# A change to a kernel

A Trainium2 kernel in raw Bass. Each change is traced through the code before it is run; then its result is given, and at the end why.

## The inputs

From the reference program:

~~~python
D_MODEL = 1024
BATCH = 1
SEQ = 256
DEPTH = 1
CHUNK = 64
D_MIX = D_MODEL
N_GROUPS = 4
GROUP_W = D_MIX // N_GROUPS
HEAD_DIM = 64
FOX_HEADS = GROUP_W // HEAD_DIM
FOX_DH = HEAD_DIM
Q_BLOCK = 128
FOX_BIAS_INIT = 2.0
GDN_HEADS = GROUP_W // HEAD_DIM
GDN_DK = HEAD_DIM
GDN_DV = HEAD_DIM
GDN_CONV = 4
HG_HEADS = GROUP_W // HEAD_DIM
HG_DK = HEAD_DIM
HG_DV = HEAD_DIM
HG_KW = HG_HEADS * HG_DK
GLA_HEADS = GROUP_W // HEAD_DIM
GLA_DV = HEAD_DIM
GLA_DK = HEAD_DIM // 2
GLA_KW = GLA_HEADS * GLA_DK
GLA_RANK = 16
GLA_NORM = 16.0
LA_BLOCK = 16
D_FF = ((8 * D_MODEL // 3 + 255) // 256) * 256
FFN_CONV = 3
EPS = 1e-6
IN_SIZES = (
    3 * GROUP_W, FOX_HEADS,
    3 * GROUP_W, GDN_HEADS, GDN_HEADS, GROUP_W,
    HG_KW, HG_KW, GROUP_W, GROUP_W,
    2 * GLA_KW, GROUP_W, GLA_RANK, GROUP_W,
)
IN_COLS = sum(IN_SIZES)
A_HEADS = 8
A_HEAD_DIM = 64
A_WIDTH = A_HEADS * A_HEAD_DIM
MOBA_BLOCK = 256
MOBA_TOPK = 3
MOBA_Q_CHUNK = 32
B_HEADS = 8
B_NOPE = 64
B_ROPE = 32
def setup_inputs(seed=0):
    out = dict(first_inputs(seed))
    for name, value in second_inputs(seed + 1).items():
        if name != "x":
            out[name + "_2"] = value
    return out
def setup_inputs(seed=0):
    import zlib
    import numpy as np
    out = dict(_drawn_inputs(seed))
    spreads = {}
    factors = {'fox_b_f': 19.006,
     'gla_b_gk': 4.737,
     'ffn_conv_b': 4.253,
     'mix_norm_g_2': 8.0,
     'q_norm_g_2': 8.0,
     'kv_norm_g_2': 8.0,
     'ffn_norm_g_2': 43.766,
     'final_norm_g_2': 7.497}
    for name, (base, spread) in spreads.items():
        noise = np.random.default_rng([zlib.crc32(name.encode()), seed]).standard_normal(out[name].shape)
        drawn = base * np.exp(spread * noise) if base else spread * noise
        out[name] = jnp.asarray(drawn.astype(out[name].dtype))
    for name, factor in factors.items():
        out[name] = (out[name] * factor).astype(out[name].dtype)
    return out
~~~

## The kernel

This version passes the check below. Parts that the changes do not touch are left out, as marked.

~~~python
import math
import numpy as np
import concourse.bass as bass
from concourse import mybir
F32 = mybir.dt.float32
F16 = mybir.dt.float16
I32 = mybir.dt.int32
U32 = mybir.dt.uint32
ALU = mybir.AluOpType
ACT = mybir.ActivationFunctionType
AX = mybir.AxisListType
DEBUG = ()
S = 256
D = 1024
DFF = 2816
EPS = 1e-6
# ... lines 17 to 22 left out
SLOT = 2048
NSLOTS = 5
AHEAD = 10
FIRST = 8
RELAYED = (2, 4, 6, 8, 10, 12)
W_UP = 64.0
X_UP = 16.0
# ... lines 30 to 45 left out
SECOND_GROUPS = [512] * 7 + [416]
# ... lines 47 to 54 left out
        parts.append(np.ascontiguousarray(a, dtype=np.float32))
# ... lines 56 to 84 left out
CONSTS = constant_block()
NCONST = CONSTS.shape[1]
# ... lines 87 to 100 left out
NROWS = _o
def n_pieces(widths):
    return [(g, half, w) for g, w in enumerate(widths) for half in range(2)]
class Lane:
    def __init__(self, eng, sem):
        self.e = eng
        self.sem = sem
        self.n = 0
        self.past = {}
    def wait(self, *marks):
        for m in marks:
            if m is None:
                continue
            if type(m) is list:
                self.wait(*m)
                continue
            sem, value = m
            if self.past.get(id(sem), 0) < value:
                self.e.wait_ge(sem, value)
                self.past[id(sem)] = value
    def mark(self, ins):
        ins.then_inc(self.sem, 1)
        self.n += 1
        return (self.sem, self.n)
    def now(self):
        return (self.sem, self.n)
class Banks:
    def __init__(self, tensors, pe):
        self.free = [(t, None) for t in tensors]
        self.pe = pe
    def take(self):
        t, m = self.free.pop(0)
        self.pe.wait(m)
        return t
# ... lines 135 to 145 stand in the diff
        if self.issued >= len(self.loads):
            return
        k = self.issued % NSLOTS
        src = self.loads[self.issued]
        self.lane.wait(mark)
        n = src.shape[1]
        self.lane.e.dma_start(self.tensor[:, k * SLOT:k * SLOT + n], src).then_inc(self.sems[k], 16)
        self.issued += 1
# ... lines 154 to 177 stand in the diff
        m = self.A.mark(self.A.e.activation(hi[:, 0:n], ap, ACT.Copy, scale=W_UP))
# ... lines 179 to 185 stand in the diff
        return self.marks[self.taken - 1]
    def give(self, mark):
        self.fill(mark)
class Arena:
    def __init__(self, tensor, size):
        self.t, self.size, self.at = tensor, size, 0
    def take(self, *shape):
        n = int(np.prod(shape))
        assert self.at + n <= self.size, (self.at, n, self.size)
        ap = self.t[:, self.at:self.at + n]
        self.at += n
        if len(shape) == 2:
            return ap.rearrange("p (a b) -> p a b", a=shape[0])
        if len(shape) == 3:
            return ap.rearrange("p (a b c) -> p a b c", a=shape[0], b=shape[1])
        return ap
    def reset(self):
        self.at = 0
def bc(ap, *shape):
    return ap.broadcast_to([ap.shape[0], *shape])
def program(nc, d, out, dbg):
# ... lines 207 to 209 left out
    V = Lane(nc.vector, nc.alloc_semaphore("vector_done"))
    A = Lane(nc.scalar, nc.alloc_semaphore("scalar_done"))
    P = Lane(nc.tensor, nc.alloc_semaphore("tensor_done"))
    G = Lane(nc.gpsimd, nc.alloc_semaphore("gpsimd_done"))
    Y = Lane(nc.sync, nc.alloc_semaphore("sync_done"))
    banks = Banks([nc.alloc_psum_tensor(f"bank{i}", [128, 512], F32) for i in range(8)], P)
    cst = sbuf("cst", NCONST)
    cols = sbuf("cols", NCOLS)
    rows = sbuf("rows", NROWS)
    X = sbuf("X", 2 * D)[:, :].rearrange("p (t n) -> p t n", t=2)
    HT = sbuf("HT", 2 * D)[:, :].rearrange("p (c n) -> p c n", c=8)
    ring_t = sbuf("ring", NSLOTS * SLOT)
    small = sbuf("small", 1024)
    tempo = Arena(small, 1024)
    ARENA = 33920
    arena = Arena(sbuf("arena", ARENA), ARENA)
    def K(name):
        a, n = CONST_AT[name]
        return cst[:, a:a + n]
    def C(name, i=0, n=1):
        a, _ = COL_AT[name]
        return cols[:, a + i:a + i + n]
    def R(name):
        a, n = ROW_AT[name]
        return rows[:, a:a + n]
    ident = K("ident")
# ... lines 236 to 248 stand in the diff
        for n in sizes:
            loads.append(flat[at:at + 128 * n].rearrange("(p n) -> p n", p=128))
            at += 128 * n
    list_loads(d["w_in_t"], [2048] * 3)
    list_loads(d["w_in_n"], [4 * w for _, _, w in n_pieces(FIRST_GROUPS)])
# ... lines 254 to 259 left out
    list_loads(d["w_out2_n"], [2048] * 4)
    list_loads(d["w_query_t"], [2048] * 8)
    list_loads(d["sub_t"], [2048])
    loads.extend(d["expert_u"][q] for q in range(FIRST + AHEAD))
    for q in range(64):
# ... lines 265 to 273 stand in the diff
        if turn[0] % 2:
            A.wait(after)
            if scale is None:
                return A.mark(nc.scalar.copy(dst, src))
            return A.mark(nc.scalar.activation(dst, src, ACT.Copy, scale=scale))
        V.wait(after)
        if scale is None:
            return V.mark(nc.vector.tensor_copy(dst, src))
        return V.mark(nc.vector.tensor_scalar(dst, src, scale, None, ALU.mult))
    def v(ins):
        return V.mark(ins)
    def a(ins):
        return A.mark(ins)
    nv, na, nt, ng = nc.vector, nc.scalar, nc.tensor, nc.gpsimd
    def power_mhalf(ap, after):
        n = ap.shape[-1]
        G.wait(after)
        return G.mark(ng.tensor_tensor(ap, ap, K("half")[:, 0:n], ALU.pow))
    def barrier():
        marks = [lane.now() for lane in (V, A, P, G)]
# ... lines 294 to 350 stand in the diff
        nt.matmul(out_, stat[0], mov[1], start=False, stop=False)
        return nt.matmul(out_, stat[1], mov[0], start=False, stop=stop)
    def project_n(hT, h_marks, widths, sink, chunks=8, per=4, splits=None):
        for g, w in enumerate(widths):
            pieces = []
            for c0 in range(0, chunks, per):
                if splits:
                    h_, l_, m = splits.take()
                    pieces.append(([x_.rearrange("p (c n) -> p c n", n=w) for x_ in (h_, l_)], m))
                else:
                    ap, m = ring.take()
                    pieces.append((ap.rearrange("p (c n) -> p c n", n=w), m))
            for t in range(2):
                b = banks.take()
                P.wait(h_marks)
                ts_ = slice(t * 128, (t + 1) * 128)
                for c in range(chunks):
                    ap, m = pieces[c // per]
                    P.wait(m)
                    st, sp = c == 0, c == chunks - 1
                    if splits:
                        mm = three(b[:, 0:w], [x_[:, c, ts_] for x_ in hT], [x_[:, c % per, :] for x_ in ap], st, sp)
                    else:
                        mm = nt.matmul(b[:, 0:w], hT[:, c, ts_], ap[:, c % per, :], start=st, stop=sp)
                pm = P.mark(mm)
                sink(g, t, b, pm, UN if splits else None)
                if t == 1:
                    for _ in pieces:
                        (splits or ring).give(pm)
                yield
    def products_t(source, n, hT, h_marks, sink):
        for i in range(n):
# ... lines 383 to 385 left out
            P.wait(m, h_marks)
            for k in range(2):
                o_, cols_ = b[:, k * 256:(k + 1) * 256], slice(k * 128, (k + 1) * 128)
# ... lines 389 to 397 left out
    def to_heads_T(srcs, after, dst, rows_n, scale=None):
        marks = []
        for k0 in range(0, len(srcs), 4):
            b = banks.take()
            P.wait(after)
# ... lines 403 to 406 left out
            cm = copy_out(dst[0:rows_n, k0:k0 + n, :],
# ... lines 408 to 412 left out
    def head_rstd(src, n_heads, width, after, mean=True, scale=1.0, sq=None):
        if sq is None:
            sq = arena.take(2, n_heads * width)
        ss = tempo.take(2 * n_heads)
        V.wait(after)
# ... lines 418 to 432 left out
    def out_norm(o, o_mark, gain, dst, gate=None, gate_mark=None):
# ... lines 434 to 447 left out
    def attention(n_heads, qT, kT, vN, scale, o, bias=None, ready=None):
# ... lines 449 to 456 left out
        for h in range(n_heads):
# ... lines 458 to 476 left out
            a(na.activation(sc[k][:, 0:128], sc[k][:, 0:128], ACT.Exp, bias=mx[:, 2 * h:2 * h + 1],
                            accum_out=sums[:, 2 * h:2 * h + 1]))
            em = a(na.activation(sc[k][:, 128:384], sc[k][:, 128:384], ACT.Exp, bias=mx[:, 2 * h + 1:2 * h + 2],
                                 accum_out=sums[:, 2 * h + 1:2 * h + 2]))
# ... lines 481 to 489 left out
            cm = copy_out(pt[k], b[:, 0:384], pm)
# ... lines 491 to 494 left out
            P.wait(cm)
# ... lines 496 to 502 left out
            if j == 3:
                h0 = h - 3
# ... lines 505 to 507 left out
                m = v(nv.tensor_tensor(
                    o[:, :, h0 * 64:h0 * 64 + 256].rearrange("p t (h w) -> p t h w", w=64),
                    ob[:, :].rearrange("p (t h w) -> p t h w", t=2, w=64),
                    rec[:, 2 * h0:2 * h0 + 8].rearrange("p (h t) -> p t h", t=2).unsqueeze(3)
# ... lines 512 to 516 left out
    def by_turns(*gens):
        live = list(gens)
        while live:
            for g in list(live):
                try:
                    next(g)
                except StopIteration:
                    live.remove(g)
                yield
    def run(*gens):
        for _ in by_turns(*gens):
            pass
    def soft_terms(dst, x, after):
        V.wait(after)
        m = v(nv.scalar_tensor_tensor(out=dst, in0=x, scalar=-1.0, in1=x, op0=ALU.mult, op1=ALU.min))
        A.wait(m)
        m = a(na.activation(dst, dst, ACT.Exp))
        A.wait(m)
        return a(na.activation(dst, dst, ACT.Ln, bias=1.0))
    def log_sigmoid(dst, x, after):
# ... lines 537 to 544 stand in the diff
    mixers_at = arena.at
    conv = arena.take(6, 256)
    MIX = HT.rearrange("p c n -> p (c n)").rearrange("p (t n) -> p t n", t=2)
    p1_marks = [None] * 6
    def cols_of(name):
        at = FIRST_AT[name]
        return P1[:, :, at:at + dict(FIRST_COLS)[name]]
    state = {}
    def gdn_conv():
        cm = []
        def sink(piece, b, pm):
            A.wait(pm)
            for k in range(2):
                i, at = 2 * piece + k, k * 256
                am = a(na.activation(conv[:, i, :], b[:, at:at + 256], ACT.Copy, scale=C("gconv", 4 * i + 3)))
            for k in range(2):
                i, at = 2 * piece + k, k * 256
                last = am
                for j in (1, 2, 3):
                    V.wait(pm, last)
                    last = v(nv.scalar_tensor_tensor(out=conv[:, i, j:256], in0=b[:, at:at + 256 - j],
                                                     scalar=C("gconv", 4 * i + 3 - j), in1=conv[:, i, j:256],
                                                     op0=ALU.mult, op1=ALU.add))
            banks.give(b, last)
            cm.append(last)
        yield from products_t(ring, 3, HT, h_marks, sink)
        A.wait(cm[-1])
# ... lines 572 to 592 left out
    first = first_projection()
# ... lines 594 to 596 left out
    def gdn():
# ... lines 598 to 628 left out
        pm = P.mark(mm)
# ... lines 630 to 664 left out
        G.wait(m)
# ... lines 666 to 669 left out
        for j in range(2):
            G.wait(mg)
# ... lines 672 to 674 left out
        for src, dst, mm_ in ((kn, knT, mk), (kb, kbT, mk), (qn, qnT, mq), (qi, qiT, mq)):
# ... lines 676 to 715 left out
        def make_off(t, lev):
            AD, QK, m = tile[t]
            G.wait(m, off_free[t][lev - 2] if lev >= 2 else None)
# ... lines 719 to 801 left out
        for j in range(4):
            t, jj = j // 2, j % 2
            now, nxt = St[j % 2], St[(j + 1) % 2]
# ... lines 805 to 858 left out
    def blocks_T(srcs, after, dst):
        marks = []
        for k0 in range(0, len(srcs), 2):
            b = banks.take()
            P.wait(after)
# ... lines 864 to 868 left out
            cm = copy_out(dst[:, k0:k0 + n, :], b[:, 0:n * 256].rearrange("p (k n) -> p k n", k=n), pm)
# ... lines 870 to 872 left out
    def decayed(nb, qT, kT, t_marks, loga, l_mark, vN, v_mark, hm, done):
# ... lines 874 to 876 left out
        for h in range(4):
            G.wait(t_marks)
# ... lines 879 to 898 left out
        for lev in range(8):
# ... lines 900 to 913 left out
            G.wait(em, q_free[k])
            half = []
# ... lines 916 to 923 left out
            if lev < 7:
                for t in range(2):
                    b = banks.take()
                    P.wait(qm, half)
# ... lines 928 to 936 left out
            else:
                XT = arena.take(4, 128)
                b = banks.take()
                P.wait(qm, half)
# ... lines 941 to 956 left out
        pm = P.mark(mm)
# ... lines 958 to 963 left out
    def hgrn():
# ... lines 965 to 975 left out
        qT, kT = arena.take(2, 256), arena.take(2, 256)
# ... lines 977 to 981 left out
        def done(o, m):
            state["mix2"] = out_norm(o, m, "hgo", MIX[:, :, 512:768], g, gm)
        yield from decayed(2, qT, kT, tm, la, lm, cols_of("hg_i"), p1_marks[2], "hm64", done)
    def gla():
# ... lines 986 to 989 left out
        pm = P.mark(tr)
# ... lines 991 to 1001 left out
        pm = P.mark(mm)
# ... lines 1003 to 1015 left out
        qT, kT = arena.take(1, 256), arena.take(1, 256)
# ... lines 1017 to 1021 left out
        def done(o, m):
            state["mix3"] = out_norm(o, m, "glao", MIX[:, :, 768:1024], g, gm)
        yield from decayed(1, qT, kT, tm, la, lm, cols_of("gla_v"), p1_marks[2], "hm32", done)
    def fox():
        q, k = cols_of("fox_q"), cols_of("fox_k")
        at = FIRST_AT["fox_q"]
# ... lines 1028 to 1031 left out
        qT, kT = arena.take(8, 128), arena.take(8, 128)
# ... lines 1033 to 1041 left out
        cm = []
        for h0 in (0, 2):
# ... lines 1044 to 1058 left out
        yield from attention(4, lambda h: qT[0:64, 2 * h:2 * h + 2, :].rearrange("p t n -> p (t n)"),
                             lambda h: kT[0:64, 2 * h:2 * h + 2, :].rearrange("p t n -> p (t n)"),
                             lambda h, t: cols_of("fox_v")[:, t, h * 64:(h + 1) * 64], 0.125, o,
                             bias=lambda h: crow[0:1, h, :], ready=[tm, cm, p1_marks[4]])
        state["mix0"] = out_norm(o, marks_out[-1], "foxo", MIX[:, :, 0:256])
    s_gk = nc.alloc_semaphore("w_gk_landed")
    def fox_after_projection():
        yield from first
        yield from fox()
    barrier()
    arena.at = mixers_at
    run(gdn(), fox_after_projection())
    barrier()
    arena.at = mixers_at
    run(hgrn(), gla())
    mix_marks = [state["mix0"], state["mix1"], state["mix2"], state["mix3"]]
    def whole_T(src, after, dst, chunks):
        marks = []
        for t in range(2):
            for c0 in range(0, chunks, 4):
                n = min(4, chunks - c0)
                b = banks.take()
                P.wait(after)
                for i in range(n):
                    tr = nt.transpose(b[:, i * 128:(i + 1) * 128], src[:, t, (c0 + i) * 128:(c0 + i + 1) * 128], ident)
                pm = P.mark(tr)
                m = copy_out(dst[:, c0:c0 + n, t * 128:(t + 1) * 128],
                             b[:, 0:n * 128].rearrange("p (c n) -> p c n", c=n), pm)
# ... lines 1087 to 1098 stand in the diff
            A.wait(marks)
            nc.scalar.dma_start(dbg[name], ap).then_inc(s, 16)
            A.wait((s, 16))
# ... lines 1102 to 1122 stand in the diff
        u_ = us[i % 4]
        A.wait(pm, us_free[i % 4], tap_mark)
        for k in range(2):
            blk, at = i + 22 * k, k * 256
            am = a(na.activation(u_[:, k, :], b[:, at:at + 256], ACT.Identity, scale=C("fconv", 3 * blk + 2),
                                 bias=C("fbias", blk)))
        for k in range(2):
            blk, at = i + 22 * k, k * 256
            last = am
            for j in (1, 2):
                V.wait(pm, last)
                last = v(nv.scalar_tensor_tensor(out=u_[:, k, j:256], in0=b[:, at:at + 256 - j],
                                                 scalar=C("fconv", 3 * blk + 2 - j), in1=u_[:, k, j:256],
                                                 op0=ALU.mult, op1=ALU.add))
            if k == 0:
                first = last
        banks.give(b, last)
        A.wait(first)
        sm = a(na.activation(u_[:, 0, :], u_[:, 0, :], ACT.Silu))
        G.wait(sm, last)
# ... lines 1143 to 1174 stand in the diff
    ppos = arena.take(2)
# ... lines 1176 to 1182 stand in the diff
        V.wait(m)
        m = v(nv.tensor_scalar(ang[:, t, :], K("freq"), posf[:, t:t + 1], None, ALU.mult))
    for which, shift in ((0, 0.25), (1, 0.0)):
        V.wait(m)
        m = v(nv.tensor_scalar(kk, ang, 1.0 / TWO_PI, shift, ALU.mult, ALU.add))
        V.wait(m)
        m = v(nv.tensor_scalar(kk, kk, ROUND, None, ALU.add))
        V.wait(m)
        m = v(nv.tensor_scalar(kk, kk, -ROUND, None, ALU.add))
        dst = rot[:, which]
        V.wait(m)
        m = v(nv.scalar_tensor_tensor(out=dst, in0=kk, scalar=-PI_A, in1=ang, op0=ALU.mult, op1=ALU.add))
        for part in (PI_B, PI_C):
            V.wait(m)
            m = v(nv.scalar_tensor_tensor(out=dst, in0=kk, scalar=-part, in1=dst, op0=ALU.mult, op1=ALU.add))
        if which == 0:
            V.wait(m)
            m = v(nv.tensor_scalar(dst, dst, math.pi / 2, None, ALU.add))
        V.wait(m)
        m = v(nv.tensor_scalar(dst, dst, 3.1415925, -3.1415925, ALU.min, ALU.max))
# ... lines 1203 to 1209 stand in the diff
        g += second_at[0]
        w = SECOND_GROUPS[g]
        m = copy_out(P2[:, t, g * 512:g * 512 + w], b[:, 0:w], pm, un)
        banks.give(b, m)
        p2_marks.append(m)
    def rope(t, buf, n_heads, stride, at, half, f0, after):
        x = buf[:, t, :].rearrange("p (h w) -> p h w", w=stride)
        x1 = x[:, :, at:at + half]
        x2 = x[:, :, at + half:at + 2 * half]
        c_ = cos[:, t, f0:f0 + half].unsqueeze(1).broadcast_to([128, n_heads, half])
        s_ = sin[:, t, f0:f0 + half].unsqueeze(1).broadcast_to([128, n_heads, half])
        tmp = [rtmp[i][:, 0:n_heads * half].rearrange("p (h w) -> p h w", w=half) for i in range(4)]
        V.wait(after, rot_mark)
        v(nv.tensor_tensor(tmp[0], x1, c_, ALU.mult))
        v(nv.tensor_tensor(tmp[1], x2, s_, ALU.mult))
        v(nv.tensor_tensor(tmp[2], x2, c_, ALU.mult))
        m = v(nv.tensor_tensor(tmp[3], x1, s_, ALU.mult))
        V.wait(m)
        v(nv.tensor_tensor(x1, tmp[0], tmp[1], ALU.subtract))
        m = v(nv.tensor_tensor(x2, tmp[2], tmp[3], ALU.add))
        V.wait(m)
        return m
# ... lines 1232 to 1239 stand in the diff
    second_at[0] = 4
    second = project_n(HT, h_marks, SECOND_GROUPS[4:], sink2)
    def moba():
        m = [rope(t, P2[:, :, 0:1024], 16, 64, 0, 32, 0, p2_marks[0:4]) for t in range(2)]
        qT, kT = arena.take(16, 128), arena.take(16, 128)
        q, k = P2[:, :, 0:512], P2[:, :, 512:1024]
        tm = to_heads_T([q[:, t, h * 64:(h + 1) * 64] for h in range(8) for t in range(2)], m, qT, 64)
# ... lines 1247 to 1249 left out
        yield from attention(8, lambda h: qT[0:64, 2 * h:2 * h + 2, :].rearrange("p t n -> p (t n)"),
# ... lines 1251 to 1254 left out
    def latent():
# ... lines 1256 to 1258 left out
        qT, kT = arena.take(16, 128), arena.take(16, 128)
        wq = qT.rearrange("p k n -> p (k n)")[:, 0:1536]
        wkv = kT.rearrange("p k n -> p (k n)")[:, 0:1024]
        s_lat = nc.alloc_semaphore("latent_weights_landed")
# ... lines 1263 to 1270 left out
        cm = []
# ... lines 1272 to 1290 left out
        for t in range(2):
            for g0, gw in ((0, 384), (384, 384)):
                b = banks.take()
                P.wait(cm, wqm)
# ... lines 1295 to 1302 left out
        for t in range(2):
            for g0 in (0, 512):
                b = banks.take()
                P.wait(cm, wkm)
# ... lines 1307 to 1313 left out
        for t in range(2):
# ... lines 1315 to 1317 left out
            G.wait(m, kvm)
# ... lines 1319 to 1334 left out
    run(moba(), latent(), second)
    dump("ya", YA, state["ya"])
    dump("yb", YB, state["yb"])
# ... lines 1338 to 1340 left out
    barrier()
    yT = HT
    m = whole_T(YA, state["ya"], yT[:, 0:4, :], 4) + whole_T(YB, state["yb"], yT[:, 4:8, :], 4)
    merged = gates[:, :, 0:1024]
    mm_marks = []
    def sink_a(g, t, b, pm, un):
# ... lines 1347 to 1350 left out
        mm_marks.append(m_)
    def sink_b(g, t, b, pm, un):
        V.wait(pm, gm)
        ap = gates[:, t, 1024 + g * 512:1024 + (g + 1) * 512]
        m_ = v(nv.tensor_tensor(ap, ap, b[:, :], ALU.mult))
        banks.give(b, m_)
        V.wait(m_, mm_marks)
        dst = gates[:, t, g * 512:(g + 1) * 512]
# ... lines 1359 to 1374 stand in the diff
    Wh = [arena.take(256).bitcast(F16).rearrange("p (j n) -> p j n", j=2) for _ in range(2)]
    Wl = [arena.take(256).bitcast(F16).rearrange("p (j n) -> p j n", j=2) for _ in range(2)]
# ... lines 1377 to 1384 stand in the diff
    Vh, Vl = ([arena.take(1024).bitcast(F16) for _ in range(2)] for _ in range(2))
    first_E_at = arena.at
    Uh, Ul = ([arena.take(1024).bitcast(F16) for _ in range(2)] for _ in range(2))
    arena.at = first_E_at
    first_E = [arena.take(2, 256) for _ in range(FIRST)]
# ... lines 1390 to 1395 stand in the diff
    eq2 = cst[:, at0 + 2048:at0 + 2304].bitcast(F16).rearrange("p (t n) -> p t n", t=16)
    oh2 = [small[:, 512 * k:512 * (k + 1)].bitcast(F16).rearrange("p (s t n) -> p s t n", s=2, t=16)
           for k in range(2)]
    for k in range(6):
        at = topk_at + 1024 * k
        oh1.append(arena.t[:, at:at + 1024].bitcast(F16).rearrange("p (t n) -> p t n", t=16))
# ... lines 1402 to 1421 stand in the diff
        q_marks.append(m_)
    run(products_t(splits, 8, (xh, xl), x_split, query_sink))
    barrier()
    arena.at = after_q
    ap, skm = ring.take()
# ... lines 1427 to 1434 left out
    cand = qT[:, 0:8, :]
# ... lines 1436 to 1441 left out
    assert arena.at <= first_E_at and first_E_at + 512 * FIRST <= ARENA - 256
# ... lines 1443 to 1457 left out
    def top16(values, val, ix, spare):
        first = [v(nv.max(val[i][:, 0:8], values[i])) for i in range(2)]
        second = []
        for i in range(2):
            V.wait(first[i])
# ... lines 1463 to 1465 left out
        for i in range(2):
            V.wait(second[i])
            second[i] = v(nv.max(val[i][:, 8:16], spare[i]))
        for i in range(2):
            V.wait(second[i])
# ... lines 1471 to 1477 left out
    def choose(t):
        tv = top[t].rearrange("p (h s) k -> p h s k", s=2)
        cm = []
        for h in range(8):
# ... lines 1482 to 1484 left out
            G.wait(m, s_marks, chosen_marks[0])
# ... lines 1486 to 1491 left out
        for h in range(0, 8, 2):
            V.wait(cm[h + 1])
# ... lines 1494 to 1514 left out
        for s_ in range(2):
# ... lines 1516 to 1551 left out
    def weigh(Q, s, relay=False):
# ... lines 1553 to 1556 left out
        if relay:
            G.wait(slot_marks[s // 8], oh_free[k], iota_mark, oh_ready[0])
# ... lines 1559 to 1595 left out
    def gelu(q, b, um, scale):
        e = E_of(q)
        A.wait(um, w_marks.get(q - AHEAD) if q >= FIRST + AHEAD else None)
# ... lines 1599 to 1621 left out
    run(choose(1), name_slots(0), look_ahead(range(6, 12), 2))
    run(name_slots(1), weigh(0, 0, True), weigh(0, 1, True), look_ahead(range(12, 14), 2))
    oh_ready[0] = [lane.now() for lane in (V, A, P, G)]
    run(all_of(*(by_turns(*(weigh(0, s, s in RELAYED) for s in range(n, min(n + 3, 16)))) for n in range(2, 16, 3))),
        look_ahead(range(14, FIRST + AHEAD), 6))
    barrier()
    acc = [banks.take() for _ in range(4)]
    u_free, v_free, wb_free = [None, None], [None, None], [None, None]
    u_split, v_split, w_split = {}, {}, {}
    def split(ap, mark, hi, lo, free):
        A.wait(mark, free)
        m_ = a(na.activation(hi, ap, ACT.Copy, scale=W_UP))
        V.wait(m_, free)
        return v(nv.scalar_tensor_tensor(out=lo, in0=ap, scalar=W_UP, in1=hi, op0=ALU.mult, op1=ALU.subtract))
    def prepare(n):
        k = n % 2
        ap, m_ = ring.take()
        v_split[n] = split(ap, m_, Vh[k], Vl[k], v_free[k])
        ring.give(v_split[n])
        if FIRST <= n < 64 - AHEAD:
            ap, m_ = ring.take()
            u_split[n] = split(ap, m_, Uh[k], Ul[k], u_free[k] or [w_marks[i] for i in range(FIRST)])
            ring.give(u_split[n])
        e = E_of(n)
        Q = n // 16
        G.wait(e_marks[n], gw_marks[Q % 2])
        m_ = G.mark(ng.tensor_tensor(e, e, GW[Q % 2][:, 2 * (n % 16):2 * (n % 16) + 2, :], ALU.mult))
        A.wait(m_, wb_free[k])
# ... lines 1650 to 1655 stand in the diff
        Q = q // 16
        turns = {14: (14, 15), 15: ()}.get(q % 16, (q % 16,)) if Q < 3 else ()
        weighing = [weigh(Q + 1, s) for s in turns]
        for w_ in weighing:
# ... lines 1660 to 1665 stand in the diff
            w_h = Uh[k].rearrange("p (j c n) -> p j c n", j=2, c=8)
            w_l = Ul[k].rearrange("p (j c n) -> p j c n", j=2, c=8)
            for j in range(2):
                o_ = b[:, j * 256:(j + 1) * 256]
                for c in range(8):
                    nt.matmul(o_, w_h[:, j, c, :], xh[:, c, :], start=(c == 0), stop=False)
                    nt.matmul(o_, w_h[:, j, c, :], xl[:, c, :], start=False, stop=False)
                    mm = nt.matmul(o_, w_l[:, j, c, :], xh[:, c, :], start=False, stop=(c == 7))
            um = P.mark(mm)
            u_free[k] = um
            e_marks[q + AHEAD] = gelu(q + AHEAD, b, um, 1.0 / (W_UP * X_UP))
# ... lines 1677 to 1723 stand in the diff
    Y.wait((s_out, 32))
def lay_n(w, widths, per=4):
    chunks = w.shape[0] // 128
    v = w.reshape(chunks, 128, -1)
    flat, at = [], 0
    for g in widths:
        for c0 in range(0, chunks, per):
            flat.append(v[c0:c0 + per, :, at:at + g].transpose(1, 0, 2).ravel())
        at += g
    return np.concatenate(flat)
def kernel(**inputs):
# ... lines 1735 to 1741 left out
    at, part = 0, {}
# ... lines 1743 to 1763 left out
    arrays = {
# ... lines 1765 to 1767 left out
        "rows": np.tile(row[None, :], (128, 1)),
# ... lines 1769 to 1785 left out
        "final_g": np.tile(x["final_norm_g_2"][None, :], (128, 1)),
# ... lines 1787 to 1798 left out
~~~

## The check

Each version is built for the chip and then run in the instruction-level simulator with its race detector on. The run must end, and the outputs must be finite and agree with the reference within bounds. A version can fail by a data race, a semaphore race, a deadlock, NaN or inf, wrong values, a read of memory that it has not written, or a refusal by the build. The simulator fills memory that was never written with NaN and refuses most reads of bytes that still belong to an earlier tile.

## Change 1, to the kernel above

~~~diff
--- before.py
+++ after.py
@@ -135,11 +135,12 @@
     def give(self, t, m):
         self.free.append((t, m))
 class Ring:
-    def __init__(self, lane, tensor, sems, loads):
+    def __init__(self, lane, tensor, sems, loads, after):
         self.lane, self.tensor, self.sems, self.loads = lane, tensor, sems, loads
         self.issued = 0
         self.taken = 0
-        self.freed = 0
+        self.held, self.released = [], {}
+        self.lane.wait(after)
         for _ in range(NSLOTS):
             self.issue(None)
     def issue(self, mark):
@@ -154,24 +155,29 @@
     def take(self):
         i = self.taken
         self.taken += 1
+        self.held.append(i)
         k = i % NSLOTS
         n = self.loads[i].shape[1]
         return self.tensor[:, k * SLOT:k * SLOT + n], (self.sems[k], 16 * (i // NSLOTS + 1))
-    def give(self, mark):
-        self.freed += 1
-        self.issue(mark)
+    def give(self, mark, i=None):
+        i = self.held[0] if i is None else i
+        self.held.remove(i)
+        self.released[i] = mark
+        while self.issued - NSLOTS in self.released:
+            self.issue(self.released.pop(self.issued - NSLOTS))
 class Splits:
-    def __init__(self, ring, A, V, bufs, count):
+    def __init__(self, ring, A, V, bufs, count, first, free=None):
         self.ring, self.A, self.V, self.bufs = ring, A, V, bufs
         self.count, self.filled, self.taken = count, 0, 0
         self.marks = []
-        for _ in bufs:
-            self.fill(None)
+        for _ in range(first):
+            self.fill(free)
     def fill(self, free):
         if self.filled >= self.count:
             return
         hi, lo = self.bufs[self.filled % len(self.bufs)]
         self.filled += 1
+        i = self.ring.taken
         ap, landed = self.ring.take()
         n = ap.shape[1]
         self.A.wait(landed, free)
@@ -179,7 +185,7 @@
         self.V.wait(m, free)
         m = self.V.mark(self.V.e.scalar_tensor_tensor(out=lo[:, 0:n], in0=ap, scalar=W_UP, in1=hi[:, 0:n],
                                                       op0=ALU.mult, op1=ALU.subtract))
-        self.ring.give(m)
+        self.ring.give(m, i)
         self.marks.append((hi[:, 0:n], lo[:, 0:n], m))
     def take(self):
         self.taken += 1
@@ -236,13 +242,18 @@
     ones = K("ones")
     s_in = nc.alloc_semaphore("inputs_landed")
     s_x = nc.alloc_semaphore("x_landed")
-    xin = d["x"].rearrange("b (t p) n -> p (b t) n", p=128)
-    nc.scalar.dma_start(X[:, :, :], xin).then_inc(s_x, 16)
-    nc.scalar.dma_start(cst[:, :], d["consts"]).then_inc(s_in, 16)
+    s_rest = nc.alloc_semaphore("rest_landed")
+    s_x1 = nc.alloc_semaphore("second_tile_landed")
+    for t, s_ in ((0, s_x), (1, s_x1)):
+        nc.scalar.dma_start(X[:, t, :], d["x"][0, t * 128:(t + 1) * 128, :]).then_inc(s_, 16)
+    nc.scalar.dma_start(cst[:, 0:576], d["consts"][:, 0:576]).then_inc(s_in, 16)
     nc.scalar.dma_start(cols[:, :], d["cols"]).then_inc(s_in, 16)
-    nc.scalar.dma_start(rows[:, :], d["rows"]).then_inc(s_in, 16)
-    in_mark = (s_in, 48)
-    x_mark = (s_x, 16)
+    A.wait((s_in, 32))
+    nc.scalar.dma_start(cst[:, 576:NCONST], d["consts"][:, 576:NCONST]).then_inc(s_rest, 16)
+    nc.scalar.dma_start(rows[:, :], d["rows"]).then_inc(s_rest, 16)
+    in_mark = (s_in, 32)
+    rest_mark = (s_rest, 32)
+    x_marks = [[(s_x, 16)] * 2, [(s_x1, 16)] * 2]
     loads = []
     def list_loads(flat, sizes):
         at = 0
@@ -265,9 +276,9 @@
         loads.append(d["expert_v"][q])
         if FIRST <= q < 64 - AHEAD:
             loads.append(d["expert_u"][q + AHEAD])
-    ring = Ring(Y, ring_t, [nc.alloc_semaphore(f"slot{i}_landed") for i in range(NSLOTS)], loads)
+    ring = Ring(Y, ring_t, [nc.alloc_semaphore(f"slot{i}_landed") for i in range(NSLOTS)], loads, x_marks)
     for lane in (V, A, P, G):
-        lane.wait(in_mark, x_mark)
+        lane.wait(in_mark)
     turn = [0]
     def copy_out(dst, src, after, scale=None):
         turn[0] += 1
@@ -294,57 +305,74 @@
         for lane in (V, A, P, G):
             lane.wait(*marks)
         return marks
-    def norm_to_T(src, src_mark, gain, dst):
-        ss = tempo.take(2)
-        junk = arena.take(2, D)
-        xs = arena.take(2, D)
-        for t in range(2):
-            A.wait(src_mark)
-            m = a(na.activation(junk[:, t, :], src[:, t, :], ACT.Square, accum_out=ss[:, t:t + 1]))
-        V.wait(m)
-        m = v(nv.tensor_scalar(ss, ss, 1.0 / D, EPS, ALU.mult, ALU.add))
-        m = power_mhalf(ss, m)
-        V.wait(m)
-        marks = []
-        for t in range(2):
-            m = v(nv.tensor_scalar(xs[:, t, :], src[:, t, :], ss[:, t:t + 1], None, ALU.mult))
+    def norm_to_T(src, marks, gain, dst, xs, between=None):
+        ss = tempo.take(4)
+        got = []
+        def square(t):
+            for hf in range(2):
+                A.wait(marks[t][hf])
+                hs_ = slice(hf * 512, (hf + 1) * 512)
+                m = a(na.activation(xs[:, t, hs_], src[:, t, hs_], ACT.Square,
+                                    accum_out=ss[:, 2 * t + hf:2 * t + hf + 1]))
+            return m
+        def scaled(t, m):
+            s_ = ss[:, 2 * t:2 * t + 1]
+            V.wait(m)
+            m = v(nv.tensor_tensor(s_, s_, ss[:, 2 * t + 1:2 * t + 2], ALU.add))
+            V.wait(m)
+            m = v(nv.tensor_scalar(s_, s_, 1.0 / D, EPS, ALU.mult, ALU.add))
+            m = power_mhalf(s_, m)
+            A.wait(m)
+            V.wait(m, marks[t])
+            return [a(na.activation(xs[:, t, 0:512], src[:, t, 0:512], ACT.Copy, scale=s_)),
+                    v(nv.tensor_scalar(xs[:, t, 512:1024], src[:, t, 512:1024], s_, None, ALU.mult))]
+        def turned(t, m):
             for q in range(2):
                 b = banks.take()
-                P.wait(m)
+                P.wait(m[q])
                 for i in range(4):
                     c = 4 * q + i
                     tr = nt.transpose(b[:, i * 128:(i + 1) * 128], xs[:, t, c * 128:(c + 1) * 128], ident)
                 pm = P.mark(tr)
-                got = []
-                use_a = q == 0
                 for i in range(4):
                     c = 4 * q + i
                     o_ap = dst[:, c, t * 128:(t + 1) * 128]
                     i_ap = b[:, i * 128:(i + 1) * 128]
-                    if use_a:
+                    if q == 0:
                         A.wait(pm)
                         cm = a(na.activation(o_ap, i_ap, ACT.Copy, scale=C(gain, c)))
                     else:
                         V.wait(pm)
                         cm = v(nv.tensor_scalar(o_ap, i_ap, C(gain, c), None, ALU.mult))
                 banks.give(b, cm)
-                marks.append(cm)
-        return marks
-    def split_buffers(n):
-        return [tuple(arena.take(1024).bitcast(F16) for _ in range(2)) for _ in range(n)]
-    def split_T(src, marks):
+                got.append(cm)
+        first = scaled(0, square(0))
+        if between:
+            between()
+        second = square(1)
+        turned(0, first)
+        turned(1, scaled(1, second))
+        return got
+    def split_buffers(at):
+        return [tuple(arena.t[:, a_:a_ + 1024].bitcast(F16) for a_ in (at + 2048 * k, at + 2048 * k + 1024))
+                for k in range(4)]
+    def whole_at(at):
+        return arena.t[:, at:at + 2 * D].rearrange("p (t n) -> p t n", t=2)
+    def halves_at(at):
+        return [arena.t[:, at + 1024 * k:at + 1024 * (k + 1)].bitcast(F16).rearrange("p (c n) -> p c n", c=8)
+                for k in range(2)]
+    def split_T(src, marks, hi, lo):
         chunks = src.shape[1]
-        hi, lo = (arena.take(chunks * 128).bitcast(F16).rearrange("p (c n) -> p c n", c=chunks) for _ in range(2))
         done = []
         for t in range(2):
             for c0 in range(0, chunks, 4):
                 at = (slice(None), slice(c0, c0 + 4), slice(t * 128, (t + 1) * 128))
-                A.wait(marks)
+                A.wait(marks[2 * t + c0 // 4])
                 m = a(na.activation(hi[at], src[at], ACT.Copy, scale=X_UP))
                 V.wait(m, marks)
                 done.append(v(nv.scalar_tensor_tensor(out=lo[at], in0=src[at], scalar=X_UP, in1=hi[at],
                                                       op0=ALU.mult, op1=ALU.subtract)))
-        return hi, lo, done
+        return done
     UN = 1.0 / (W_UP * X_UP)
     def three(out_, stat, mov, start, stop):
         nt.matmul(out_, stat[0], mov[0], start=start, stop=False)
@@ -537,8 +565,9 @@
         m = soft_terms(dst, x, after)
         V.wait(m)
         return v(nv.scalar_tensor_tensor(out=dst, in0=x, scalar=0.0, in1=dst, op0=ALU.min, op1=ALU.subtract))
-    h_marks = norm_to_T(X, x_mark, "norm1", HT)
-    arena.reset()
+    h_marks = norm_to_T(X, x_marks, "norm1", HT, whole_at(0))
+    for lane in (V, A, P, G):
+        lane.wait(rest_mark)
     barrier()
     P1 = arena.take(2, NP1)
     qkv = arena.take(2, 768)
@@ -1087,12 +1116,12 @@
                 banks.give(b, m)
                 marks.append(m)
         return marks
-    x_marks = []
+    x_marks[:] = [[], []]
     def add_to_x(g, t, b, pm, un):
         V.wait(pm)
         m = v(nv.tensor_tensor(X[:, t, g * 512:(g + 1) * 512], X[:, t, g * 512:(g + 1) * 512], b[:, :], ALU.add))
         banks.give(b, m)
-        x_marks.append(m)
+        x_marks[t].append(m)
     def dump(name, ap, marks):
         if name in dbg:
             s = nc.alloc_semaphore("dbg_" + name)
@@ -1102,21 +1131,40 @@
     dump("mix", MIX, mix_marks)
     barrier()
     arena.reset()
-    MT = arena.take(8, 256)
-    mT = whole_T(MIX, mix_marks, MT, 8)
-    run(project_n(MT, mT, [512, 512], add_to_x))
-    barrier()
-    arena.reset()
-    tempo.reset()
-    h_marks = norm_to_T(X, x_marks, "norm2", HT)
-    barrier()
-    arena.reset()
+    arena.at = 512
     act = arena.take(22, 256)
     us = [arena.take(2, 256) for _ in range(4)]
+    MT = arena.take(8, 256)
+    x_scaled_at = arena.at
+    halves_place = x_scaled_at + 2048
+    bufs = split_buffers(halves_place + 2048)
+    mT = whole_T(MIX, mix_marks, MT, 8)
+    held = []
+    def add_but_last(g, t, b, pm, un):
+        if (g, t) == (1, 1):
+            held.append((g, t, b, pm, un))
+        else:
+            add_to_x(g, t, b, pm, un)
+    def add_held():
+        while held:
+            add_to_x(*held.pop(0))
+    def out_product(hT, hT_marks, bufs, count):
+        x_marks[:] = [[], []]
+        steps = project_n(hT, hT_marks, [512, 512], add_but_last)
+        for _ in range(3):
+            next(steps)
+        splits = Splits(ring, A, V, bufs, count, 2)
+        run(steps)
+        return splits
+    splits = out_product(MT, mT, bufs, 22)
+    tempo.reset()
+    h_marks = norm_to_T(X, x_marks, "norm2", HT, whole_at(x_scaled_at), add_held)
     us_free = [None] * 4
     act_marks = []
-    splits = Splits(ring, A, V, split_buffers(4), 22)
-    h0, h1, hs_marks = split_T(HT, h_marks)
+    h0, h1 = halves_at(halves_place)
+    hs_marks = split_T(HT, h_marks, h0, h1)
+    splits.fill(None)
+    splits.fill(None)
     taps = C("fconv", 0, 132)
     tap_mark = v(nv.tensor_scalar(taps, taps, UN, None, ALU.mult))
     def ffn_sink(i, b, pm):
@@ -1143,32 +1191,11 @@
         gm = G.mark(ng.tensor_tensor(act[:, i, :], u_[:, 0, :], u_[:, 1, :], ALU.mult))
         us_free[i % 4] = gm
         act_marks.append(gm)
+    for _ in range(2):
+        splits.fill(None)
     run(products_t(splits, 22, (h0, h1), hs_marks, ffn_sink))
-    xb = [banks.take() for _ in range(4)]
-    for q in range(11):
-        ap, m = ring.take()
-        w = ap.rearrange("p (c n) -> p c n", c=2)
-        P.wait(m)
-        for c in range(2):
-            k = 2 * q + c
-            P.wait(act_marks[k])
-            for t in range(2):
-                for hf in range(2):
-                    mm = nt.matmul(xb[2 * t + hf][:, :], act[:, k, t * 128:(t + 1) * 128],
-                                   w[:, c, hf * 512:(hf + 1) * 512], start=(k == 0), stop=(k == 21))
-        pm = P.mark(mm)
-        ring.give(pm)
-    x_marks.clear()
-    for t in range(2):
-        for hf in range(2):
-            add_to_x(hf, t, xb[2 * t + hf], pm, None)
-    barrier()
-    arena.reset()
-    tempo.reset()
-    dump("x1", X, x_marks)
-    h_marks = norm_to_T(X, x_marks, "mix", HT)
-    barrier()
-    arena.reset()
+    up_done = P.now()
+    arena.at = 0
     rot = arena.take(2, 2, 48)
     ang = arena.take(2, 48)
     kk = arena.take(2, 48)
@@ -1176,7 +1203,7 @@
     s_pos = nc.alloc_semaphore("positions_landed")
     with nc.allow_non_contiguous_dma(reason="positions to partitions"):
         nc.gpsimd.dma_start(ppos.bitcast(I32), d["positions"].rearrange("b (t p) -> p (b t)", p=128)).then_inc(s_pos, 16)
-    posf = tempo.take(2)
+    posf = arena.take(2)
     V.wait((s_pos, 16))
     m = v(nv.tensor_copy(posf, ppos.bitcast(I32)))
     for t in range(2):
@@ -1203,7 +1230,33 @@
     A.wait(m)
     rot_mark = a(na.activation(rot, rot, ACT.Sin))
     cos, sin = rot[:, 0], rot[:, 1]
-    barrier()
+    xb = [banks.take() for _ in range(4)]
+    for q in range(11):
+        ap, m = ring.take()
+        w = ap.rearrange("p (c n) -> p c n", c=2)
+        P.wait(m, act_marks[2 * q:2 * q + 2])
+        order = [(c, t) for c in range(2) for t in range(2)] if q < 10 else [(c, t) for t in range(2) for c in range(2)]
+        for c, t in order:
+            k = 2 * q + c
+            for hf in range(2):
+                mm = nt.matmul(xb[2 * t + hf][:, :], act[:, k, t * 128:(t + 1) * 128],
+                               w[:, c, hf * 512:(hf + 1) * 512], start=(k == 0), stop=(k == 21))
+            if q == 10 and (c, t) == (1, 0):
+                first_done = P.mark(mm)
+        pm = P.mark(mm)
+        ring.give(pm)
+    tile_done = [first_done, pm]
+    def add_tile(t):
+        for hf in range(2):
+            add_to_x(hf, t, xb[2 * t + hf], tile_done[t], None)
+    bufs = split_buffers(halves_place + 2048)
+    splits = Splits(ring, A, V, bufs, 8, 3, up_done)
+    x_marks[:] = [[], []]
+    add_tile(0)
+    tempo.reset()
+    h_marks = norm_to_T(X, x_marks, "mix", HT, whole_at(x_scaled_at), lambda: add_tile(1))
+    dump("x1", X, x_marks)
+    arena.at = 512
     P2 = arena.take(2, NP2)
     p2_marks = []
     def sink2(g, t, b, pm, un):
@@ -1232,8 +1285,8 @@
     rtmp = [arena.take(512) for _ in range(4)]
     second_at = [0]
     before = arena.at
-    splits = Splits(ring, A, V, split_buffers(4), 8)
-    h0, h1, hs_marks = split_T(HT, h_marks)
+    hs_marks = split_T(HT, h_marks, h0, h1)
+    splits.fill(up_done)
     run(project_n((h0, h1), hs_marks, SECOND_GROUPS[0:4], sink2, splits=splits))
     barrier()
     arena.at = before
@@ -1359,16 +1412,8 @@
         mm_marks.append(v(nv.tensor_tensor(dst, dst, ap, ALU.add)))
     run(project_n(yT[:, 0:4, :], m, [512, 512], sink_a, chunks=4, per=4))
     run(project_n(yT[:, 4:8, :], m, [512, 512], sink_b, chunks=4, per=4))
-    P_done = P.now()
-    A.wait(P_done)
-    V.wait(P_done)
-    mT = whole_T(merged, mm_marks, HT, 8)
-    x_marks.clear()
-    run(project_n(HT, mT, [512, 512], add_to_x))
     barrier()
     arena.reset()
-    tempo.reset()
-    dump("x3", X, x_marks)
     main_E = [arena.take(2, 256) for _ in range(AHEAD)]
     xh, xl = (arena.take(1024).bitcast(F16).rearrange("p (c n) -> p c n", c=8) for _ in range(2))
     slots16 = arena.take(512).bitcast(F16).rearrange("p (k n) -> p k n", k=4)
@@ -1377,8 +1422,6 @@
     iota16 = arena.take(64).bitcast(F16)
     slotf = arena.take(256)
     shared_at = arena.at
-    h_marks = norm_to_T(X, x_marks, "ffn", HT)
-    arena.at = shared_at
     GW = [arena.take(32, 256)]
     topk_at = arena.at
     GW.append(arena.take(32, 256))
@@ -1390,6 +1433,13 @@
     arena.at = topk_at
     def E_of(q):
         return first_E[q] if q < FIRST else main_E[(q - FIRST) % AHEAD]
+    qT = arena.take(16, 256)
+    after_q = arena.at
+    mT = whole_T(merged, mm_marks, HT, 8)
+    splits = out_product(HT, mT, split_buffers(after_q), 8)
+    tempo.reset()
+    h_marks = norm_to_T(X, x_marks, "ffn", HT, whole_at(shared_at), add_held)
+    dump("x3", X, x_marks)
     at0, _ = CONST_AT["causal"]
     oh1 = [cst[:, at0 + 1024 * k:at0 + 1024 * (k + 1)].bitcast(F16).rearrange("p (t n) -> p t n", t=16)
            for k in range(2)]
@@ -1402,20 +1452,11 @@
     for k in range(4):
         at = topk_at + 6144 + 512 * k
         oh2.append(arena.t[:, at:at + 512].bitcast(F16).rearrange("p (s t n) -> p s t n", s=2, t=16))
-    x_split = []
-    for t in range(2):
-        for c0 in (0, 4):
-            at = (slice(None), slice(c0, c0 + 4), slice(t * 128, (t + 1) * 128))
-            A.wait(h_marks)
-            m = a(na.activation(xh[at], HT[at], ACT.Copy, scale=X_UP))
-            V.wait(m, h_marks)
-            x_split.append(v(nv.scalar_tensor_tensor(out=xl[at], in0=HT[at], scalar=X_UP, in1=xh[at],
-                                                     op0=ALU.mult, op1=ALU.subtract)))
+    x_split = split_T(HT, h_marks, xh, xl)
+    for _ in range(2):
+        splits.fill(None)
     iota_mark = v(nv.tensor_copy(iota16, K("iota")))
-    qT = arena.take(16, 256)
     q_marks = []
-    after_q = arena.at
-    splits = Splits(ring, A, V, split_buffers(4), 8)
     def query_sink(i, b, pm):
         m_ = copy_out(qT[:, 2 * i:2 * i + 2, :], b[:, :].rearrange("p (k n) -> p k n", k=2), pm, UN)
         banks.give(b, m_)
@@ -1650,6 +1691,8 @@
         hm = a(na.copy(Wh[k], e))
         G.wait(hm, wb_free[k])
         w_marks[n] = G.mark(ng.tensor_tensor(Wl[k], e, Wh[k], ALU.subtract))
+    gain = arena.t[:, first_E_at:first_E_at + D]
+    s_fg = nc.alloc_semaphore("final_gain_landed")
     prepare(0)
     for q in range(64):
         k = q % 2
@@ -1660,6 +1703,9 @@
             next(w_)
         if q + 1 < 64:
             prepare(q + 1)
+        if q == 64 - AHEAD + 1:
+            A.wait(u_free, V.now())
+            nc.scalar.dma_start(gain, d["final_g"]).then_inc(s_fg, 16)
         if FIRST <= q < 64 - AHEAD:
             b = banks.take()
             P.wait(u_split[q])
@@ -1677,47 +1723,43 @@
         P.wait(v_split[q], w_marks[q])
         w_h = Vh[k].rearrange("p (j n) -> p j n", j=2)
         w_l = Vl[k].rearrange("p (j n) -> p j n", j=2)
-        for j in range(2):
-            for t_ in range(2):
-                for hf in range(2):
-                    o_ = acc[2 * t_ + hf][:, :]
-                    cs = slice(hf * 512, (hf + 1) * 512)
-                    ts_ = slice(t_ * 128, (t_ + 1) * 128)
-                    nt.matmul(o_, Wh[k][:, j, ts_], w_h[:, j, cs], start=(q == 0 and j == 0), stop=False)
-                    nt.matmul(o_, Wh[k][:, j, ts_], w_l[:, j, cs], start=False, stop=False)
-                    mm = nt.matmul(o_, Wl[k][:, j, ts_], w_h[:, j, cs], start=False, stop=(q == 63 and j == 1))
+        order = [(j, t_) for j in range(2) for t_ in range(2)]
+        for j, t_ in order if q < 63 else sorted(order, key=lambda o: o[1]):
+            for hf in range(2):
+                o_ = acc[2 * t_ + hf][:, :]
+                cs = slice(hf * 512, (hf + 1) * 512)
+                ts_ = slice(t_ * 128, (t_ + 1) * 128)
+                nt.matmul(o_, Wh[k][:, j, ts_], w_h[:, j, cs], start=(q == 0 and j == 0), stop=False)
+                nt.matmul(o_, Wh[k][:, j, ts_], w_l[:, j, cs], start=False, stop=False)
+                mm = nt.matmul(o_, Wl[k][:, j, ts_], w_h[:, j, cs], start=False, stop=(q == 63 and j == 1))
+            if q == 63 and (j, t_) == (1, 0):
+                first_done = P.mark(mm)
         pm = P.mark(mm)
         v_free[k] = pm
         wb_free[k] = pm
         for w_ in weighing:
             run(w_)
-    x_marks.clear()
+    res, junk = whole_at(0), whole_at(2 * D)
+    ss = K("half")[:, 12:16]
+    s_out = nc.alloc_semaphore("out_stored")
+    acc_done = [first_done, pm]
     for t in range(2):
         for hf in range(2):
-            V.wait(pm)
-            xs_ = X[:, t, hf * 512:(hf + 1) * 512]
-            m = v(nv.scalar_tensor_tensor(out=xs_, in0=acc[2 * t + hf][:, :], scalar=1.0 / W_UP, in1=xs_,
-                                          op0=ALU.mult, op1=ALU.add))
-            x_marks.append(m)
-    dump("x4", X, x_marks)
-    gain = arena.t[:, 0:D]
-    s_fg = nc.alloc_semaphore("final_gain_landed")
-    A.wait(V.now())
-    nc.scalar.dma_start(gain, d["final_g"]).then_inc(s_fg, 16)
-    res = arena.t[:, D:3 * D].rearrange("p (t n) -> p t n", t=2)
-    junk = arena.t[:, 3 * D:5 * D].rearrange("p (t n) -> p t n", t=2)
-    tempo.reset()
-    ss = K("half")[:, 14:16]
-    A.wait(x_marks)
-    for t in range(2):
-        m = a(na.activation(junk[:, t, :], X[:, t, :], ACT.Square, accum_out=ss[:, t:t + 1]))
-    V.wait(m)
-    m = v(nv.tensor_scalar(ss, ss, 1.0 / D, EPS, ALU.mult, ALU.add))
-    m = power_mhalf(ss, m)
-    V.wait(m, (s_fg, 16))
-    s_out = nc.alloc_semaphore("out_stored")
-    for t in range(2):
-        m = v(nv.scalar_tensor_tensor(out=res[:, t, :], in0=X[:, t, :], scalar=ss[:, t:t + 1], in1=gain,
+            hs_ = slice(hf * 512, (hf + 1) * 512)
+            V.wait(acc_done[t])
+            m = v(nv.scalar_tensor_tensor(out=X[:, t, hs_], in0=acc[2 * t + hf][:, :], scalar=1.0 / W_UP,
+                                          in1=X[:, t, hs_], op0=ALU.mult, op1=ALU.add))
+            A.wait(m)
+            m = a(na.activation(junk[:, t, hs_], X[:, t, hs_], ACT.Square,
+                                accum_out=ss[:, 2 * t + hf:2 * t + hf + 1]))
+        s_ = ss[:, 2 * t:2 * t + 1]
+        V.wait(m)
+        m = v(nv.tensor_tensor(s_, s_, ss[:, 2 * t + 1:2 * t + 2], ALU.add))
+        V.wait(m)
+        m = v(nv.tensor_scalar(s_, s_, 1.0 / D, EPS, ALU.mult, ALU.add))
+        m = power_mhalf(s_, m)
+        V.wait(m, (s_fg, 16))
+        m = v(nv.scalar_tensor_tensor(out=res[:, t, :], in0=X[:, t, :], scalar=s_, in1=gain,
                                       op0=ALU.mult, op1=ALU.mult))
         Y.wait(m)
         nc.sync.dma_start(out[0, t * 128:(t + 1) * 128, :], res[:, t, :]).then_inc(s_out, 16)
~~~

### Trace

1. The hunks in order.
 - `Ring` gets a start wait, a `held` list and a `released` dict; a release may name its index.
 - `Splits` gets `first` and `free` arguments, and gives back a named ring index.
 - The input loads are split over `s_x`, `s_x1`, `s_in` (two loads) and `s_rest` (two loads).
 - `norm_to_T` works per tile in a caller-given `xs`, with an optional `between`; `split_buffers`, `whole_at` and `halves_at` use fixed arena offsets; `split_T` takes its destinations.
 - The first norm is followed by waits on `rest_mark`.
 - `x_marks` becomes two lists.
 - The mix output product, norm2 and the FFN share one arena layout from 512, without barriers.
 - Rotary work moves before the down product; the down product closes tile 0 early.
 - The second projection and the query section prefill split buffers.
 - The final gain loads early; the tail goes tile by tile.

2. Inputs. `s_in` gets 16 + 16, and `A.wait((s_in, 32))` waits for the full total, so no partial count is used. `s_rest` is the same with 32. Each X tile has its own semaphore. `Lane.wait` recurses into lists, so `[[(s_x, 16)] * 2, ...]` is accepted. The first norm reads `ident`, `half` and `cols`. Whether `half` lies in constant columns 0 to 575 stands in left-out lines. All four lanes wait `rest_mark` before mixer work.

3. `Ring`. At start issued = 5. A give of index 0 makes `issued - NSLOTS` = 0 present, so load 5 is issued with load 0's mark. If index 2 is released while 0 and 1 are held, nothing is issued; on the release of 0 and then 1, loads 5, 6 and 7 follow, each with its own mark. At the end `issue` returns without a step, but the key was popped, so the loop ends. Each slot keeps its own semaphore, and its next load waits for its readers. This closes.

4. `norm_to_T`. Does V overwrite xs under A's square? `scaled` does `V.wait(m)` on the last square mark, and G and A waits follow. Transposes with q = 0 read columns 0 to 511, written by A (`m[0]`); q = 1 reads 512 to 1023, written by V (`m[1]`). `got` is t0q0, t0q1, t1q0, t1q1, which matches `marks[2 * t + c0 // 4]` in `split_T`. This closes.

5. FFN layout, in floats: act 512 to 6144, us to 8192, MT to 10240, xs to 12288, halves to 14336, four split buffers to 22528, under 33920. The rotary tables take 192 + 96 + 96 + 2 + 2 = 388, below 512. No overlap.

6. `out_product`. `project_n` with 8 chunks and per = 4 takes two pieces per group. Three `next` calls run (g0,t0), (g0,t1) and (g1,t0), so all four output-weight loads are taken before `Splits` takes the fifth and sixth. The two g1 pieces stay in `held`; the splits release by their own index. `run(steps)` then gives `held[0]` twice, which are the g1 pieces. The held bank for (1,1) is added in `between`, before `square(1)` reads `marks[1]`, so that list has two entries. This closes.

7. Fills of the FFN splits. `bufs` has four entries (`for k in range(4)`). The question is how many fills happen before P takes any.
 - `Splits(ring, A, V, bufs, count, 2)`: fills 0 and 1, in buffers 0 and 1.
 - After `split_T`: `splits.fill(None)` twice, fills 2 and 3, in buffers 2 and 3.
 - After `ffn_sink`: `for _ in range(2): splits.fill(None)`, fills 4 and 5.

 `self.bufs[self.filled % len(self.bufs)]` with filled = 4 gives buffer 0, and with 5 gives buffer 1. `taken` is still 0, so no product has read them. The other places are 3 + 1 = 4 for the second projection and 2 + 2 = 4 for the queries; only this one makes six.

8. Does anything hold fill 4 back from buffer 0? `self.A.wait(landed, free)` has free = None, and `landed` is only the load of that ring slot, which depends on an earlier V mark and not on a product. V waits for A's mark alone. On the other side, `products_t` does `P.wait(m, h_marks)`, where m is the mark of fill 0 and `h_marks` is `hs_marks`, all V marks issued before fill 4. So P may read `hi` and `lo` of buffer 0 as soon as `split_T` is done, while A and V write weights of load 4 there. No semaphore connects the two in either direction, and engines are ordered only through semaphores, as the Trainium skill's architecture overview states. This is an unordered read and write of the same SBUF bytes, and buffer 1 has the same.

9. Could the count limit it? `count` is 22, so `if self.filled >= self.count` does not stop fill 4. Later gives go on: the product of piece 0 calls give, which performs fill 6 into buffer 2 with P's mark for piece 0, before piece 2 (also buffer 2) is read. So the rotation stays two ahead through all 22 pieces, and products for pieces 0, 1, 2 and on can also get later weights. Wrong values would follow where the write wins.

10. Remaining places. The down product's order for q = 10 puts both c of t = 0 first; `first_done` is marked after (1,0), the last matmul into the tile 0 banks. In the tail, `sorted` by t_ gives (0,0), (1,0), (0,1), (1,1), and the mark is right. The gain load at q = 55 lands on the Uh area, whose last reader is q = 53; `A.wait(u_free, V.now())` covers P and V. `junk` overlaps `main_E[5]`, used for n = 63; P waited `w_marks[63]`, and A waits through V on P. `ss` uses half columns 12 to 15 while `pow` reads column 0. These close.

11. Weighing. Everything before the FFN closes on the printed lines. The first fault is the pair of extra fills: buffers 0 and 1 are rewritten by A and V with no order against P's reads. The missing order holds on every schedule, so the race detector should report it before outputs are compared; wrong values are the consequence behind it. The forecast is a data race.

Verdict before the run: it fails with a data race (chance of passing: 3 in 100).

### Result

The version failed with a data race.

~~~text
RaceCondition: Single-core race (core 0)
READ(arena) without proper synchronization with prior op WRITE(arena) which is Activation instruction #136, but this READ is only synchronized with Activation instructions through #133.
Prior Instruction I-2022 : ACT Activation wait:S[slot3_landed]>=80 out=[dt.float16@arena_set+28672:[[67840, 128], [1, 2048]]] in=[dt.float32@ring_set+6144:[[10240, 128], [1, 2048]], 0, 64, 0] func=ActivationFunctionType.Copy  update:S[scalar_done]++1
Current Instruction I-2037 :  PE Matmult wait:S[vector_done]>=277 out=[dt.float32@bank3_set:[[512, 128], [1, 256]]] in=[dt.float16@arena_set+24576:[[67840, 128], [1, 256]], dt.float16@arena_set+28672:[[67840, 128], [1, 128]]] start_tensor_calc=True stop_tensor_calc=False tile_size=(128, 128) tile_position=(0, 0) 
~~~

## Trying a fix

Steps 7 and 8 found this fault. `Activation instruction #136` is fill 4, waiting `slot3_landed>=80` and writing float16 offset 28672, float 14336, `hi` of buffer 0. The PE matmult I-2037 reads it after `vector_done>=277`, which covers Activation only through #133. With four buffers, a repair must limit the prefill to four.

~~~diff
--- before.py
+++ after.py
@@ -1192,6 +1192,4 @@
         us_free[i % 4] = gm
         act_marks.append(gm)
-    for _ in range(2):
-        splits.fill(None)
     run(products_t(splits, 22, (h0, h1), hs_marks, ffn_sink))
     up_done = P.now()
~~~

With fills 0 to 3 before the products, each of the four buffers is filled once. Fill 4 then comes from the give for piece 0 and carries P's mark, so A and V wait for the last read of buffer 0; the rotation continues so through all 22 pieces. The ring count stays consistent, since every fill releases its own index. A later fault in the second projection, the queries or the tail may have been hidden, but their fill counts are four. Chance of passing: 91 in 100.

The patched version passed the check.

The run confirms the cause and that four prefills suffice; the patched version was not run on a chip. The patch cures the fault and leaves no prefill out that a free buffer could hold, so the change stays whole. The forecast's "carries P's mark" and "all 22 pieces" rest on left-out lines of `products_t`, a guess that the pass bears out. The printed code shows no other place to mend.

## Why change 1 failed

The rule comes from the code: a rotating buffer may be refilled only when the write is ordered behind its last reader, here by the reader's mark, so the fills without such an order may number at most the buffers. Before the change, `for _ in bufs: self.fill(None)` tied the two counts together, one unguarded fill per buffer. The Trainium skill's architecture overview calls unsynchronized concurrent access to the same memory a real hazard, so a chip could also multiply by weights of the wrong piece (not run).

The trace in hindsight. The forecast was right. Step 7 decided it by counting the fills, and step 8 showed that nothing orders the extra ones.

Step 8 is false where it says the load "depends on an earlier V mark and not on a product". Fill 4's load reuses the ring slot five loads back, which is the piece just before fill 0: the last output-weight piece, released with P's mark `pm` of the output product. That product precedes the FFN reads, so the race stands.

Step 9 rested on left-out lines of `products_t` for its give. Its "through all 22 pieces" also goes too far: with fill n + 6 after piece n, the fills end at fill 21, which goes into the buffer of piece 17, so the buffers of pieces 18 to 21 are not rewritten before their reads. Step 2 left open whether `half` lies in columns 0 to 575; the patched version keeps that load split and passes, so in the simulator the doubt is settled. Step 11 overstates where it says that everything before the FFN "closes on the printed lines": step 2 had left that point open.

To carry over. When prefills of a rotating buffer are moved or split over several places, add up every unguarded fill before the first consumer and compare the sum with the number of buffers.
